# A change to a kernel

A Trainium2 kernel in raw Bass. Each change is traced through the code before it is run; then its result is given, and at the end why.

## The inputs

From the reference program:

~~~python
D_MODEL = 1024
BATCH = 1
SEQ = 512
DEPTH = 2
GRID_W = 64
CTX_LEN = 256
N_MIXERS = 2
EXPAND = 2
D_BRANCH = EXPAND * D_MODEL
FNET_GROUPS = 8
FNET_GROUP_DIM = D_BRANCH // FNET_GROUPS
RET_QK_DIM = 256
RET_HEADS = D_MODEL // RET_QK_DIM
RET_V_DIM = D_BRANCH // RET_HEADS
RET_CHUNK = 128
RET_IN_DIM = 2 * RET_HEADS * RET_QK_DIM + 2 * D_BRANCH
ROPE_BASE = 10000.0
EPS = 1e-6
N_FNET_LAYERS = (DEPTH + 1) // 2
N_RET_LAYERS = DEPTH // 2
kernel_name = 'hybrid_fnet_retention_dit_trunk'
_drawn_inputs = setup_inputs
def setup_inputs(seed: int = 0) -> dict:
    key = jax.random.key(seed)
    ks = jax.random.split(key, 16)
    f32 = jnp.float32
    nrm = lambda k, s: jax.random.normal(k, s, f32)
    return {
        'x': nrm(ks[0], (BATCH, SEQ, D_MODEL)),
        'c': nrm(ks[1], (BATCH, D_MODEL)),
        'ctx': nrm(ks[2], (BATCH, CTX_LEN, D_MODEL)),
        'c_ctx': nrm(ks[3], (D_MODEL,)),
        'norm_g': 1.0 + 0.02 * nrm(ks[4], (DEPTH, D_MODEL)),
        'ada_w': nrm(ks[5], (DEPTH, D_MODEL, 3 * D_MODEL)) * (0.5 * D_MODEL ** -0.5),
        'ada_b': 0.01 * nrm(ks[6], (DEPTH, 3 * D_MODEL)),
        'fnet_w_in': nrm(ks[7], (N_FNET_LAYERS, D_MODEL, 2 * D_BRANCH)) * D_MODEL ** -0.5,
        'fnet_w_out': nrm(ks[8], (N_FNET_LAYERS, D_BRANCH, D_MODEL)) * D_BRANCH ** -0.5,
        'ret_w_in': nrm(ks[9], (N_RET_LAYERS, D_MODEL, RET_IN_DIM)) * D_MODEL ** -0.5,
        'ret_w_out': nrm(ks[10], (N_RET_LAYERS, D_BRANCH, D_MODEL)) * D_BRANCH ** -0.5,
        'ret_decay': (-5.0 - jnp.arange(RET_HEADS, dtype=f32))[None, None, :]
                     + 0.1 * nrm(ks[11], (N_RET_LAYERS, 2, RET_HEADS)),
        'final_g': 1.0 + 0.02 * nrm(ks[12], (D_MODEL,)),
    }
def setup_inputs(seed=0):
    import zlib
    import numpy as np
    out = dict(_drawn_inputs(seed))
    spreads = {}
    factors = {'norm_g': 6.865, 'ada_b': 4.977, 'final_g': 2.888}
    for name, (base, spread) in spreads.items():
        noise = np.random.default_rng([zlib.crc32(name.encode()), seed]).standard_normal(out[name].shape)
        drawn = base * np.exp(spread * noise) if base else spread * noise
        out[name] = __import__('jax').numpy.asarray(drawn.astype(out[name].dtype))
    for name, factor in factors.items():
        out[name] = (out[name] * factor).astype(out[name].dtype)
    return out
~~~

## The kernel

This version passes the check below. Parts that the changes do not touch are left out, as marked.

~~~python
from contextlib import ExitStack
import numpy as np
import concourse.bass as bass
from concourse import mybir
F32 = mybir.dt.float32
F32R = mybir.dt.float32r
I32 = mybir.dt.int32
ALU = mybir.AluOpType
ACT = mybir.ActivationFunctionType
P = 128
D = 1024
KT = D // P
LAT, CTX = 512, 256
TOK = LAT + CTX
TT = TOK // P
DB = 2048
FT = DB // P
GROUPS, GDIM = 8, 256
HEADS, QK, DV = 4, 256, 512
# ... lines 20 to 22 left out
HALF = LAT // 2 + 1
CHALF = CTX // 2 + 1
NF = HALF + CHALF
NB, CB = HALF + 1, CHALF + 1
FEAT_COLS = 2 * P + P + GROUPS
SLOT = 1024
SLOT_ADA0 = 0
SLOT_U = SLOT_ADA0 + 16
SLOT_Z = SLOT_U + 2 * GROUPS
Z_PER = 6
SLOT_OUT0 = SLOT_Z + Z_PER * GROUPS
UNITS = 28
SLOT_KC = SLOT_OUT0 + UNITS
SLOT_HEAD = SLOT_KC + 2
HEAD_PER = 12
SLOT_OUT1 = SLOT_HEAD + HEAD_PER * HEADS
SLOTS = SLOT_OUT1 + 2 * KT
RAW_BUFS = 3
# ... lines 41 to 43 left out
DVE_SHIFT = 5
# ... lines 45 to 47 left out
DOTS = 4 * GROUPS
RING_OUT0, RING_KC = SLOT_OUT0 - DOTS, SLOT_KC - DOTS
# ... lines 50 to 56 left out
SPLIT0 = 6
PHASES = {
# ... lines 59 to 64 left out
PRODUCTS = (
# ... lines 66 to 73 left out
DIFFERENCE = 4
RIGHT = {2: ((0, 1), (1, 1), ALU.subtract), 3: ((1, 0), (0, 0), ALU.subtract),
         4: ((0, 0), (1, 1), ALU.add), 5: ((0, 0), (0, 1), ALU.add), 6: ((1, 0), (1, 1), ALU.add)}
HOMES = (0, 1, 2, 3, 0, 2, 1)
STEPS = [(q, i) for q in (2, 3, 4, 6, 5) for i in range(PAIRS)]
UNIT_STEPS = [[] for _ in range(UNITS)]
for _n in range(len(STEPS)):
# ... lines 81 to 115 stand in the diff
    _, bufs, first, before = PHASES[phase]
    buf = (n + first) % bufs
    return buf, 16 * (before[buf] + n // bufs + 1)
# ... lines 119 to 150 left out
def rope_tables():
# ... lines 152 to 154 left out
    ang = np.concatenate([freqs[:, None] * (pos // GRID_W)[None, :].astype(np.float32),
                          freqs[:, None] * (pos % GRID_W)[None, :].astype(np.float32)], 0)
    return np.ascontiguousarray(np.concatenate([np.cos(ang), np.sin(ang)], 1).astype(np.float32))
# ... lines 158 to 165 stand in the diff
            return ctx.enter_context(nc.sbuf_tensor(name, shape, dt))
        def sem(name):
            return ctx.enter_context(nc.semaphore(name))
        ring = sb("ring", [P, 2, 2, SLOT], F32R)
        hreg = sb("hreg", [P, 4 * KT * NF], F32R)
# ... lines 171 to 174 left out
        raw = sb("raw", [P, RAW_BUFS, SLOT])
        small = sb("small", [P, 96])
        csf = sb("csf", [P, 2 * KT])
        mod_t = sb("mod_t", [P, 4 * CHUNKS, 4])
        dots = sb("dots", [P, 4, 2])
        row_mod = sb("row_mod", [P, DVE_SHIFT, 2])
        mod0 = sb("mod0", [P, 16, 2])
        mod1 = sb("mod1", [P, 32, 2])
        amul = sb("amul", [P, 2, KT, 2])
# ... lines 184 to 189 stand in the diff
        eps = sb("eps", [P, 1])
        dk = sb("dk", [P, 10, 8])
        dki = sb("dki", [P, 8], I32)
        dist = sb("dist", [P, 512 + NF])
        banks = ctx.enter_context(nc.psum_tensor("banks", [P, 8 * 512], F32))
        def bank(b, n=512, off=0, parts=P):
            return banks[0:parts, 512 * b + off:512 * b + off + n]
        def f32(ap):
            return ap.bitcast(F32)
        def one(ap, i):
            return ap[:, bass.ds(i, 1), :].rearrange("p a n -> p (a n)")
        h_hi = hreg[:, 0:KT * TOK].rearrange("p (k t) -> p k t", k=KT)
        h_lo = hreg[:, KT * TOK:2 * KT * TOK].rearrange("p (k t) -> p k t", k=KT)
        xl, xc = xreg[:, 0:KT * LAT], xreg[:, KT * LAT:KT * TOK]
        TAIL = 8192
# ... lines 205 to 208 left out
        rstd_t = gate[:, TAIL + 3328:TAIL + 3328 + TOK]
# ... lines 210 to 212 left out
        tmp_t = gate[:, 0:KT * TOK].rearrange("p (k t) -> p k t", k=KT)
# ... lines 214 to 228 left out
        at = [0]
# ... lines 230 to 234 left out
        for _ in range(2):
# ... lines 236 to 242 left out
        at[0] = 0
# ... lines 244 to 257 left out
        shift0 = dist[:, TOK + 16:TOK + 32].rearrange("p (k v) -> p k v", v=2)
# ... lines 259 to 263 left out
        def ada_slot(t):
            if t in ada_home:
                return ada_home[t], s_ada[t], 16
            buf, landed = raw_at("start", min(t, RAW_BUFS))
# ... lines 268 to 283 left out
        at[0] = 0
# ... lines 285 to 297 left out
        bias0, bias1 = small[:, 40:64], small[:, 64:88]
        decay = small[:, 88:96]
        log_g = dk[:, 9, :]
        s_small, s_feat = sem("small_in"), sem("feat_in")
        s_tok = sem("token_tables_in")
        s_x = [sem(f"x_tokens_in{i}") for i in range(TT)]
        s_raw = [sem(f"raw_in{i}") for i in range(RAW_BUFS)]
        s_ada = {t: sem(f"ada_in{t}") for t in range(SLOT_U) if t not in (0, 1, 2, 9)}
        s_xt, s_rope, s_out = sem("x_columns_in"), sem("rope_in"), sem("out_stored")
# ... lines 307 to 310 left out
        hi_done, split_done, slot_done = sem("hi_done"), sem("split_done"), sem("slot_done")
        csf_done = sem("csf_done")
        tab_hi, tab_lo = sem("table_hi_done"), sem("table_lo_done")
# ... lines 314 to 319 stand in the diff
        mid_s_hi, mid_s_lo = sem("middle_s_hi"), sem("middle_s_lo")
        sum_done, diff_done = sem("fold_sum_done"), sem("fold_diff_done")
# ... lines 322 to 331 left out
        hhi_done, hlo_done = sem("h_hi_done"), sem("h_lo_done")
# ... lines 333 to 337 left out
        scaled, sum_sq_done = sem("x_scaled"), sem("sum_sq_done")
        root_done, rstd_done = sem("root_done"), sem("rstd_done")
# ... lines 340 to 343 left out
        t_vec, t_pool = sem("t_vec"), sem("t_pool")
# ... lines 345 to 355 left out
        osq, oacc, oss = sem("o_sq_done"), sem("o_acc_done"), sem("o_sum_sq_done")
        ohi, olo = sem("o_sum_hi"), sem("o_sum_lo")
# ... lines 358 to 364 stand in the diff
        @block.sync
        def _(sp):
            def load(phase, n, t, skipped=0):
                bufs = PHASES[phase][1]
                buf = raw_at(phase, n)[0]
                sp.wait_ge(split_done, 2 * t + (2 - 2 * bufs + SPLIT0))
                sp.dma_start(raw[:, buf, :], stream[t - skipped]).then_inc(s_raw[buf], 16)
            sp.dma_start(small[:, :], small_in).then_inc(s_small, 16)
            def used(t):
                if START[t] == "P":
                    sp.wait_ge(ada_used, START[:t].count("P") + 1)
                else:
                    sp.wait_ge(early_dot, 2 * START[:t].count("D") + 2)
            def load_start(t):
# ... lines 379 to 383 left out
                dst, landed, _ = ada_slot(t)
# ... lines 385 to 406 left out
            for rows in (near, far, low):
                sp.dma_start(mid_rows_f[rows, :, :],
                             middle_in.rearrange("r (g n) -> r g n", g=GROUPS)).then_inc(s_mid, 16)
            sp.dma_start(mid_w_f, middle_w_in.rearrange("p (k g) -> p k g", k=KT)).then_inc(s_mid, 16)
# ... lines 411 to 415 left out
            with sp.Fori(0, GROUPS) as j:
                for n in range(Z_PER):
                    load("z", n, Z_PER * j + (SLOT_Z + n))
            for n, (u, second) in enumerate(RAW_USES):
                buf, _ = MIX_FIRST[u, second]
                if n < RAW_BUFS:
# ... lines 422 to 432 stand in the diff
                for n in range(HEAD_PER):
                    load("head", n, HEAD_PER * h + (SLOT_HEAD + n), UNITS)
            with sp.Fori(0, KT) as j:
                for n in range(2):
                    load("out1", n, 2 * j + (SLOT_OUT1 + n), UNITS)
            for h, own in enumerate(POOL_TILES):
                c = slice(LAT // 2 * h, LAT // 2 * (h + 1))
                for i, (a, b) in enumerate(SCALED[h]):
                    sp.wait_ge(out_vec, 2 * h + i + 1)
                    sp.dma_start(out[a:b].rearrange("m p t -> p m t")[:, :, c],
                                 x3[:, a:b, c]).then_inc(s_out, 16)
                    if h == 0 and i == 0:
                        sp.wait_ge(out_pool, own)
# ... lines 446 to 449 left out
        def _(pool):
# ... lines 451 to 503 left out
            def fold_sum(n):
                buf, landed = raw_at("u", n)
# ... lines 506 to 510 left out
            def fold_diff(n):
                buf, landed = raw_at("u", n)
# ... lines 513 to 542 left out
            def gate_group(p):
                for half in range(2):
# ... lines 545 to 553 left out
                    for a, b, lo, size in ((0, HALF, 0, HALF), (HALF, LAT, HALF - 2, -1),
                                           (LAT, LAT + CHALF, HALF, CHALF),
                                           (LAT + CHALF, TOK, NF - 2, -1)):
                        if size > 0:
                            y = y3[:, p, o + lo:o + lo + size]
                        else:
                            y = y3[:, p, n + lo:n + lo - (b - a):-1]
# ... lines 561 to 580 stand in the diff
                if n >= 2:
                    pool.wait_ge(blo, n - 1)
# ... lines 583 to 593 stand in the diff
                               nyq_p[GROUPS - 1:GROUPS, :]).then_inc(s_row, 16)
            pool.wait_ge(gated, 8 * (GROUPS - 1))
            pool.wait_ge(gated_vec, 8)
            pool.dma_start(xl, x_lat).then_inc(s_xl2, 16)
# ... lines 598 to 604 stand in the diff
                if u == 19:
                    break
            pool.wait_ge(blo, len(STEPS))
            pool.iota(dist[:, 0:896], pattern=[[1, 896]], base=-384, channel_multiplier=-1,
                      allow_small_or_imprecise_dtypes=True).then_inc(dist_set, 1)
# ... lines 610 to 617 stand in the diff
                pool.tensor_tensor(tmp_t[:, k, LAT:TOK], tmp_t[:, k, LAT:TOK], rstd_t[:, LAT:TOK],
                                   ALU.mult).then_inc(t_pool, 1)
            pool.wait_ge(rstd_done, 2)
            for k in (2, 5):
                pool.wait_ge(scaled, SUMS_OF.index((k, 0)) + 1)
# ... lines 623 to 637 left out
            def head(h, first):
                if not first:
                    norm_head(h - 1)
                def sums(n):
# ... lines 642 to 666 left out
        def _(act):
            def hi(phase, n, r, i=0, per=0, halves=(0, 1)):
                buf, landed = raw_at(phase, n)
# ... lines 670 to 687 left out
            def x_root(t):
# ... lines 689 to 692 left out
                act.activation(tok_rstd[:, t:t + 1], tok_ss[:, t:t + 1], ACT.Sqrt, scale=1.0 / D,
                               bias=eps[:, :]).then_inc(tok_root, 1)
# ... lines 695 to 701 left out
            act.activation(x_tok[:, 0, :], x_tok[:, 0, :], ACT.Copy,
                           scale=tok_rstd[:, 0:1]).then_inc(xa_done, 1)
# ... lines 704 to 709 left out
            act.activation(x_tok[:, 4, :], x_tok[:, 4, :], ACT.Copy,
                           scale=tok_rstd[:, 4:5]).then_inc(xa_done, 1)
# ... lines 712 to 714 left out
            for a, b in ((0, 2 * NB), (2 * NB, DFT_COLS)):
                act.activation(tables[0][:, a:b], xreg[:, FEAT_COLS + a:FEAT_COLS + b],
                               ACT.Copy).then_inc(tab_hi, 1)
            act.activation(odd_row, xreg[:, FEAT_COLS + DFT_COLS:TABLE_COLS], ACT.Copy).then_inc(tab_hi, 1)
# ... lines 719 to 722 left out
            for k in range(KT):
# ... lines 724 to 729 stand in the diff
                if k == 2:
# ... lines 731 to 733 left out
            act.activation(feat[0], xreg[:, 0:FEAT_COLS], ACT.Copy).then_inc(feat_hi, 1)
            act.wait_ge(s_mid, 64)
            act.activation(mid_rows, mid_rows_f, ACT.Copy).then_inc(mid_hi, 1)
            act.wait_ge(mid_zero, 2)
            act.activation(mid_w_set[:, :, 0:2, :], mid_w_f.unsqueeze(2).to_broadcast([P, KT, 2, GROUPS]),
                           ACT.Copy).then_inc(mid_hi, 1)
# ... lines 740 to 746 left out
            def copy_q(g):
                act.wait_ge(f_done, g + 1)
                act.wait_ge(ds_done, 2 * g + 2)
                act.activation(q_f, bank(5, NF), ACT.Copy).then_inc(q_copied, 1)
# ... lines 751 to 753 left out
            for g in range(GROUPS):
# ... lines 755 to 760 left out
                    fold_hi(2 * g + 3)
# ... lines 762 to 767 stand in the diff
                    act.activation(mid_s[near, :], banks[near, 512 * MID_BANK:512 * MID_BANK + NF],
                                   ACT.Copy).then_inc(mid_s_hi, 1)
                    act.activation(mid_far[far, :], banks[far, 512 * MID_BANK:512 * MID_BANK + NF],
                                   ACT.Copy).then_inc(mid_s_hi, 1)
                    act.activation(mid_s[low, :], banks[low, 512 * MID_BANK:512 * MID_BANK + NF],
                                   ACT.Copy).then_inc(mid_s_hi, 1)
                    act.wait_ge(rstd_row_mm, 1)
                    act.activation(rstd0, banks[:, 4 * 512:4 * 512 + TOK], ACT.Copy).then_inc(rstd_row, 1)
            act.wait_ge(slot_done, 2 * SLOT_Z + DONE0)
            for k in range(KT):
                act.wait_ge(h_made, 2 * k + 2)
                act.activation(h_hi[:, k, :], tmp_t[:, k, :], ACT.Copy).then_inc(hhi_done, 1)
                if k == 1:
                    hi("z", 1, SLOT_Z + 1, halves=(1,))
                    u_hi(GROUPS - 1)
# ... lines 783 to 798 stand in the diff
                    act.wait_ge(gated, 8 * 4)
                if split is not None:
                    act.wait_ge(gated, 8 * split + 8)
                    for half in range(2):
                        act.activation(right_at(half, split, 0),
                                       one(gate0[:, :, MIX * half:MIX * half + MIX], 2 * split + half),
                                       ACT.Copy).then_inc(ghi, 1)
# ... lines 806 to 841 left out
            def x1_part(i):
                m, v = SUMS_OF[i]
                a, b, x = ((0, LAT, x3), (LAT, TOK, xc3))[v]
                act.wait_ge(mixed, part_ready(i))
                act.wait_ge(acc_done, i + 3)
                act.activation(sq_t[:, i % 2, a:b], x[:, m, :], ACT.Square).then_inc(sq_done, 1)
                act.activation(tmp_t[:, m, a:b], x[:, m, :], ACT.Copy,
                               scale=amul[:, 1, m, v:v + 1]).then_inc(scaled, 1)
            for u in range(1, UNITS):
# ... lines 851 to 855 left out
                if u == 20:
                    act.wait_ge(mods, 2)
                    act.wait_ge(bsum, len(STEPS))
                    act.wait_ge(glo, FT)
# ... lines 860 to 865 stand in the diff
                else:
# ... lines 867 to 878 stand in the diff
            x1_part(14)
            for k in range(5, KT):
                h1_hi(k, 1, LAT, TOK)
            hi("kc", 1, RING_KC + 1)
            x1_part(15)
            act.wait_ge(sum_sq_done, 2)
            act.activation(tok_rms, bank(0, 4), ACT.Sqrt, scale=1.0 / D,
                           bias=eps[:, :]).then_inc(root_done, 1)
# ... lines 887 to 904 left out
            def o_root(h, b=2):
                act.wait_ge(oss, h + 1)
                act.activation(head_rstd, bank(b), ACT.Sqrt, scale=1.0 / DV,
                               bias=eps[:, :]).then_inc(oroot, 1)
# ... lines 909 to 1035 left out
        def _(dve):
# ... lines 1037 to 1041 left out
            def lo(phase, n, r, halves=(0, 1)):
                buf = raw_at(phase, n)[0]
                for a in halves:
                    c = slice(a * SLOT // 2, (a + 1) * SLOT // 2)
                    dve.wait_ge(hi_done, 2 * r + (a + 1))
                    dve.tensor_tensor(ring[:, n % 2, 1, c], raw[:, buf, c],
                                      f32(ring[:, n % 2, 0, c]), ALU.subtract).then_inc(split_done, 1)
# ... lines 1049 to 1083 left out
            def add_bias(mod, raw_mod, bias, n):
                link(dve.tensor_tensor(mod, raw_mod, bias.unsqueeze(2).to_broadcast([P, n, 2]), ALU.add))
# ... lines 1086 to 1120 left out
            def early(t):
                src, s_landed, landed = ada_slot(t)
# ... lines 1123 to 1125 left out
                for v in range(2):
                    dve.wait_ge(early_dot, 2 * d + v)
                    dve.tensor_tensor_reduce(out=dot_out, in0=src, in1=cond_rows[:, v, :],
                                             scale=1.0, scalar=0.0, op0=ALU.mult, op1=ALU.add,
# ... lines 1130 to 1142 left out
            def pe_columns(b):
                return bank(b).rearrange("p (j n) -> p j n", j=4)[:, :, 0:2]
# ... lines 1145 to 1149 left out
            for v, tokens in ((0, LAT), (1, CTX)):
                dve.tensor_scalar(fmul[:, :, v], amul[:, 0, :, v], float(tokens ** -0.5), None,
                                  ALU.mult).then_inc(f_scaled, 1)
            dve.wait_ge(f_scaled, 2)
            def transform_lo(k):
# ... lines 1155 to 1175 stand in the diff
                                  ALU.subtract).then_inc(shift_done, 1)
            early(KT)
            for k in range(KT):
                transform_lo(k)
                if k < DVE_SHIFT - 1:
                    early(12 + k)
# ... lines 1182 to 1195 stand in the diff
            dve.tensor_tensor(mid_w_set[:, :, 2, :], mid_w_f, f32(mid_w_set[:, :, 0, :]),
                              ALU.subtract).then_inc(mid_lo, 1)
            dve.wait_ge(rest_done, 1)
            dve.reciprocal(dk[:, 4, :], dk[:, 4, :]).then_inc(rest_done, 1)
            def u_lo(g):
                for kind in range(2):
                    dve.wait_ge(u_hi_done, 2 * g + kind + 1)
                    dve.tensor_tensor(u_s[g % 2][1][:, kind, :], bank(u_bank(g, kind), NF),
                                      f32(u_s[g % 2][0][:, kind, :]),
                                      ALU.subtract).then_inc(u_lo_done, 1)
# ... lines 1206 to 1219 left out
            for g in range(GROUPS):
# ... lines 1221 to 1233 left out
                if g == 0:
                    dve.wait_ge(mid_s_hi, 3)
                    dve.tensor_tensor(mid_s[far, :], banks[far, 512 * MID_BANK:512 * MID_BANK + NF],
                                      f32(mid_far[far, :]), ALU.subtract).then_inc(mid_s_lo, 1)
            for k in range(KT):
                dve.wait_ge(hhi_done, k + 1)
                dve.tensor_tensor(h_lo[:, k, :], tmp_t[:, k, :], f32(h_hi[:, k, :]),
                                  ALU.subtract).then_inc(hlo_done, 1)
                if k == 1:
                    lo("z", 1, SLOT_Z + 1, halves=(1,))
                    u_lo(GROUPS - 1)
# ... lines 1245 to 1256 stand in the diff
                    dve.wait_ge(early_dot, 2 * DVE_SHIFT)
                    dve.wait_ge(mod_zero, 1)
# ... lines 1259 to 1319 left out
            def evict(u):
                q, i = divmod(u, 4)
                if q == 0:
                    dve.wait_ge(slot_done, 2 * RING_OUT0 + 7 + i // 2 + DONE0)
                else:
                    dve.wait_ge(slot_done, 2 * (RING_OUT0 + u) + (2 + DONE0))
                    dve.wait_ge(mixed, mixed_by(u - 4))
                src = mix_bank(u)
                for r, half, sign in PRODUCTS[q][1]:
                    m, factor = 2 * i + r, mod1 if sign > 0 else minus
                    if half == 0:
                        pieces = ((x3[:, m, 0:MIX], src, 0),)
                    else:
                        pieces = ((x3[:, m, MIX:LAT], src[:, 0:LAT - MIX], 0),
                                  (xc3[:, m, :], src[:, LAT - MIX:], 1))
                    for x, product, v in pieces:
                        dve.scalar_tensor_tensor(out=x, in0=product, scalar=factor[:, m, v:v + 1], in1=x,
                                                 op0=ALU.mult, op1=ALU.add).then_inc(mixed, 1)
            def add_square(i):
                m, v = SUMS_OF[i]
                a, b = ((0, LAT), (LAT, TOK))[v]
                dve.wait_ge(sq_done, i + 1)
# ... lines 1342 to 1353 stand in the diff
                if u == 2:
                    group_lo(GROUPS - 1)
# ... lines 1356 to 1363 left out
                for v in EVICT_AT.get(u, ()):
                    evict(v)
                if u == 20:
# ... lines 1367 to 1392 stand in the diff
            evict(27)
            lo("kc", 1, RING_KC + 1)
            dve.wait_ge(acc_done, 2 * KT + 3)
            dve.sem_inc(acc_done, 1)
            dve.wait_ge(root_done, 2)
# ... lines 1398 to 1610 left out
        def _(pe):
# ... lines 1612 to 1789 left out
            def unit(u):
# ... lines 1791 to 1795 left out
                for k in range(PAIRS):
                    if k % 4 == 0:
                        split(SLOT_OUT0 + u, k // 4)
                    if i == 0:
                        if q == 1:
                            pe.wait_ge(glo, 2 * k + 2)
                        else:
                            pe.wait_ge(blo, STEPS.index((q, k)) + 1)
                    last = mm3(mix_bank(u), part_of(u % 2, P * k), (right(q, k, 0), right(q, k, 1)),
# ... lines 1805 to 1811 stand in the diff
                pe.wait_ge(acc_done, 2 * KT)
                pe.matmul(bank(5, CTX), ones[:, :], acc_t[:, LAT:TOK], start=True,
                          stop=True).then_inc(sum_sq_done, 1)
# ... lines 1815 to 1863 left out
            def head(h, first=False):
                at = lambda s: HEAD_PER * h + (SLOT_HEAD + s)
# ... lines 1866 to 1985 left out
def pairs(w, rows, cols):
    part = w[rows][:, cols]
    return [part[4 * P * i:4 * P * (i + 1)].reshape(4, P, 2 * P).transpose(1, 0, 2).reshape(P, SLOT)
            for i in range(len(rows) // (4 * P))]
def mixing(w):
    def block(place, i, k):
# ... lines 1992 to 2003 stand in the diff
    feats = [np.concatenate([GDIM * g + i, GDIM * g + np.where(i == 0, P, GDIM - i)])
             for g in range(GROUPS)]
    def group(g):
        first = fnet_in[:, GDIM * g:GDIM * g + P]
        mirrored = np.concatenate([np.zeros((D, 1), np.float32),
# ... lines 2009 to 2012 left out
        layer, first = c // 6, 512 * (c % 6)
# ... lines 2014 to 2018 left out
        slots.append(mtile(ada_w[0], cols) if START[t] == "P" else ada_w[0][:, cols].T)
# ... lines 2020 to 2030 left out
    order = np.concatenate(feats)
    def output(w):
        found = pairs(w, np.arange(DB), np.arange(2 * P))
# ... lines 2034 to 2041 left out
    for h in range(HEADS):
        halves = np.concatenate([QK * h + x1, QK * h + x1 + quarter])
# ... lines 2044 to 2055 left out
def kernel(x, c, ctx, c_ctx, norm_g, ada_w, ada_b, fnet_w_in, fnet_w_out, ret_w_in, ret_w_out,
# ... lines 2057 to 2069 left out
    stream, mix = weight_stream(ada_w, fnet_w_in[0], fnet_w_out[0], ret_w_in[0], ret_w_out[0])
    arrays = {
        "x_lat": transposed(x[0]),
        "x_ctx": transposed(ctx[0]),
        "x_rows": mirrored(x[0], ctx[0]),
        "small_in": np.concatenate([columns(c[0]), columns(c_ctx), columns(norm_g[0]),
                                    columns(norm_g[1]), columns(final_g), columns(ada_b[0]),
                                    columns(ada_b[1]),
# ... lines 2078 to 2084 stand in the diff
        "rope_in": rope_tables(),
    }
    arrays = {n: np.ascontiguousarray(a) for n, a in arrays.items()}
# ... lines 2088 to 2093 stand in the diff
~~~

## The check

Each version is built for the chip and then run in the instruction-level simulator with its race detector on. The run must end, and the outputs must be finite and agree with the reference within bounds. A version can fail by a data race, a semaphore race, a deadlock, NaN or inf, wrong values, a read of memory that it has not written, or a refusal by the build. The simulator fills memory that was never written with NaN and refuses most reads of bytes that still belong to an earlier tile.

## Change 1, to the kernel above

~~~diff
--- before.py
+++ after.py
@@ -81,35 +81,32 @@
     UNIT_STEPS[3 + 2 * (_n // 5) + (_n % 5) // 2 - (_n % 5 == 4)].append(_n)
 FIRST_ORDER = [(i, k) for part in (range(6), range(6, PAIRS)) for i in range(4) for k in part]
 MIX_BANKS = (6, 7, 0, 1, 2, 3, 4, 5)
-EVICT_AT = {5: (0, 1), 6: (2, 3, 4), 7: (5,), **{_u: (_u - 2,) for _u in range(8, UNITS)}}
+EVICT_AT = {5: (0, 1), 6: (2, 3, 4), 7: (5,), **{_u: (_u - 2,) for _u in range(8, 20)}, 20: (18, 19),
+            **{_u: (_u - 1,) for _u in range(21, UNITS)}}
 SUMS_OF = ([(m, 1) for m in range(0, KT, 2)] + [(m, v) for m in range(1, KT, 2) for v in range(2)]
            + [(m, 0) for m in range(0, KT, 2)])
-PARTS_AT = {20: (0, 1), 21: (2, 3), 23: (4, 5), 24: (6, 7), 25: (8, 9), 26: (10, 11), 27: (12,)}
+PARTS_AT = {20: (0, 1), 21: (2, 3), 22: (4, 5), 23: (6, 7), 24: (8, 9), 25: (10, 11), 26: (12,)}
 def mixed_by(u):
     return sum(1 + half for v in range(u + 1) for _, half, _ in PRODUCTS[v // 4][1])
 def part_ready(i):
     m, v = SUMS_OF[i]
     return mixed_by((8 if v else 24) + m // 2 if m % 2 == 0 else 20 + m // 2)
-def two_slots(u):
-    return len(PRODUCTS[u // 4][0]) == 2
 RAW_USES = [(u, second) for u in range(UNITS) for second in range(1 + (u // 4 == DIFFERENCE))]
 def mix_raw():
-    count, added, first, full = [23, 23, 22], [0] * RAW_BUFS, {}, {}
+    count, first = [23, 23, 22], {}
     for n, (u, second) in enumerate(RAW_USES):
         buf = (n + 2) % RAW_BUFS
         count[buf] += 1
         first[u, second] = buf, 16 * count[buf]
-        if not second:
-            added[buf] += two_slots(u) and u // 4 != DIFFERENCE
-            full[u] = buf, 16 * added[buf]
-    return first, full, count
-MIX_FIRST, MIX_FULL, _COUNT = mix_raw()
+    return first, count
+MIX_FIRST, _COUNT = mix_raw()
 _KC_FIRST = (len(RAW_USES) + 2) % RAW_BUFS
 PHASES["kc"] = (SLOT_KC, 3, _KC_FIRST, tuple(_COUNT))
 _COUNT = [c + ((b - _KC_FIRST) % RAW_BUFS < 2) for b, c in enumerate(_COUNT)]
 PHASES["head"] = (SLOT_HEAD, 3, (_KC_FIRST + 2) % RAW_BUFS, tuple(_COUNT))
 PHASES["out1"] = (SLOT_OUT1, 2, 0, tuple(c + HEAD_PER * HEADS // RAW_BUFS for c in _COUNT))
-MIX_SLOTS = [(u, j) for u in range(UNITS) for j in range(len(PRODUCTS[u // 4][0]))]
+SUMMED = [q for q in range(7) if len(PRODUCTS[q][0]) == 2 and q != DIFFERENCE]
+PLAIN = [use for use in RAW_USES if use[0] // 4 not in SUMMED]
 def u_bank(g, kind):
     return 7 - kind if g == 0 else 2 * (g % 2) + kind
 def raw_at(phase, n):
@@ -158,8 +155,8 @@
 DFT_COLS = 4 * NB + 2 * CB
 TABLE_COLS = FEAT_COLS + DFT_COLS + NB
 HF_PARTS = ((0, 0, 0, HALF), (1, HALF, NB, CHALF))
-def build(nc, x_lat, x_ctx, x_rows, small_in, cond_in, stream, mix_in, tables_in, middle_in,
-          middle_w_in, rope_in, out):
+def build(nc, x_lat, x_ctx, x_rows, small_in, cond_in, stream, mix_in, first_in, second_in, tables_in, middle_in,
+          middle_w_in, rope_in, sums, out):
     ctx = ExitStack()
     with ctx:
         def sb(name, shape, dt=F32):
@@ -184,6 +181,7 @@
         fmul = sb("fmul", [P, KT, 2])
         dc = sb("dc", [P, KT, 2])
         minus = sb("minus", [P, KT, 2])
+        base0 = sb("base0", [P, KT, 2])
         ones_r = sb("ones", [P, P], F32R)
         ones = ones_r[:, :].bitcast(F32)
         ident = sb("ident", [P, P])
@@ -314,6 +312,7 @@
         feat_hi, feat_lo = sem("feat_hi_done"), sem("feat_lo_done")
         ada_used, early_dot, row_shift = sem("ada_slot_used"), sem("early_dot_done"), sem("row_shift")
         f_scaled = sem("transform_factor")
+        base_done, end_shift = sem("shift_base_done"), sem("later_shift")
         xa_done, pair_done = sem("x_half_scaled"), sem("x_folded")
         s_mid, mid_zero = sem("middle_in"), sem("middle_zeroed")
         mid_hi, mid_lo, mid_mm = sem("middle_w_hi"), sem("middle_w_lo"), sem("middle_mm")
@@ -358,7 +357,8 @@
         oroot, orstd, onorm, ogated = (sem("o_root_done"), sem("o_rstd_done"), sem("o_norm_done"),
                                        sem("o_gated"))
         mix_sum, gated_vec, mixed = sem("mix_weights_diff"), sem("gated_by_vector"), sem("mix_added")
-        s_added = [sem(f"mix_added_in{i}") for i in range(RAW_BUFS)]
+        s_copied = [sem(f"first_blocks_{j}_copied") for j in range(len(SUMMED))]
+        s_summed = [sem(f"blocks_{j}_summed") for j in range(len(SUMMED))]
         bsum, bhi, blo = sem("right_sum"), sem("right_hi"), sem("right_lo")
         gained, out_vec, out_pool = sem("gained"), sem("out_vec"), sem("out_pool")
         block = ctx.enter_context(nc.Block())
@@ -422,11 +422,15 @@
                     sp.wait_ge(split_done, 2 * (SLOT_OUT0 - RAW_BUFS + n) + 2 + SPLIT0)
                 else:
                     v, was_second = RAW_USES[n - RAW_BUFS]
-                    if was_second:
-                        sp.wait_ge(mix_sum, 2 * (v - 4 * DIFFERENCE) + 2)
-                    else:
-                        sp.wait_ge(split_done, 2 * (SLOT_OUT0 + v) + 2 + SPLIT0)
-                sp.dma_start(raw[:, buf, :], mix_in[MIX_SLOTS.index((u, second))]).then_inc(s_raw[buf], 16)
+                    halves = 1 + was_second if v // 4 == DIFFERENCE else 2
+                    sp.wait_ge(split_done, 2 * (SLOT_OUT0 + v) + halves + SPLIT0)
+                if u // 4 in SUMMED:
+                    j = SUMMED.index(u // 4)
+                    sp.wait_ge(s_summed[j], 16)
+                    src = sums[4 * j + u % 4]
+                else:
+                    src = mix_in[PLAIN.index((u, second))]
+                sp.dma_start(raw[:, buf, :], src).then_inc(s_raw[buf], 16)
             for n in range(2):
                 load("kc", n, SLOT_KC + n, UNITS)
             with sp.Fori(0, HEADS) as h:
@@ -561,20 +565,17 @@
                         g = gate0[:, f, a:b]
                         z = z_tmp[:, f - 12, a:b] if f >= 12 else g
                         pool.tensor_tensor(g, y, z, ALU.mult).then_inc(gated, 1)
-            def add_weights(u):
-                if u < UNITS and two_slots(u) and u // 4 != DIFFERENCE:
-                    buf, landed = MIX_FIRST[u, 0]
-                    pool.wait_ge(s_raw[buf], landed)
-                    pool.dma_start(raw[:, buf, :], mix_in[MIX_SLOTS.index((u, 1))],
-                                   accum_op=ALU.add).then_inc(s_added[buf], 16)
+            def add_weights(j):
+                pool.wait_ge(s_copied[j], 16)
+                pool.dma_start(sums[4 * j:4 * j + 4], second_in[4 * j:4 * j + 4],
+                               accum_op=ALU.add, max_dma_last_dim=8192).then_inc(s_summed[j], 16)
             def subtract_weights(u):
                 if u // 4 == DIFFERENCE:
-                    (a, a_landed), (b, b_landed) = MIX_FIRST[u, 0], MIX_FIRST[u, 1]
-                    pool.wait_ge(s_raw[a], a_landed)
-                    pool.wait_ge(s_raw[b], b_landed)
-                    for c in (slice(0, SLOT // 2), slice(SLOT // 2, SLOT)):
-                        pool.tensor_tensor(raw[:, a, c], raw[:, a, c], raw[:, b, c],
-                                           ALU.subtract).then_inc(mix_sum, 1)
+                    for h in range(2):
+                        buf, landed = MIX_FIRST[u, h]
+                        pool.wait_ge(s_raw[buf], landed)
+                        pool.tensor_tensor(raw[:, buf, 0:SLOT // 2], raw[:, buf, 0:SLOT // 2],
+                                           raw[:, buf, SLOT // 2:], ALU.subtract).then_inc(mix_sum, 1)
             def sum_right(n):
                 q, i = STEPS[n]
                 (r0, h0), (r1, h1), op = RIGHT[q]
@@ -583,11 +584,11 @@
                 pool.tensor_tensor(right_sum[n % 2], gate0[:, 2 * i + r0, MIX * h0:MIX * h0 + MIX],
                                    gate0[:, 2 * i + r1, MIX * h1:MIX * h1 + MIX], op).then_inc(bsum, 1)
             for p in range(GROUPS - 2):
+                if p < len(SUMMED):
+                    add_weights(p)
                 gate_group(p)
-            add_weights(0)
             pool.wait_ge(dot_done, GROUPS)
             gate_group(GROUPS - 2)
-            add_weights(1)
             pool.wait_ge(gated_vec, 4)
             for i in range(2):
                 pool.dma_start(y3[0:1, GROUPS - 1, NF * i:NF * i + NF],
@@ -598,7 +599,6 @@
             pool.dma_start(xc, x_ctx).then_inc(s_xc2, 16)
             pool.wait_ge(s_row, 32 * GROUPS)
             for u in range(UNITS):
-                add_weights(u + 2)
                 subtract_weights(u + 1)
                 for n in UNIT_STEPS[u]:
                     sum_right(n)
@@ -610,8 +610,6 @@
             pool.wait_ge(bsum, len(STEPS))
             pool.wait_ge(glo, FT)
             pool.dma_start(gate[:, TAIL + 1536:TAIL + 2560], rope_in).then_inc(s_rope, 16)
-            for u in range(20, UNITS):
-                add_weights(u + 2)
             pool.wait_ge(rstd_done, 1)
             for k in range(KT):
                 pool.wait_ge(scaled, SUMS_OF.index((k, 1)) + 1)
@@ -724,6 +722,14 @@
                 act.wait_ge(dft_done, k + 1)
                 b = 2 * (k % 3)
                 src = banks[:, 512 * b:512 * b + 1024].rearrange("p (i n) -> p i n", i=2)
+                if k < DVE_SHIFT:
+                    act.activation(dc[:, k, :], src[:, 0, 0:NB + 1:NB], ACT.Copy).then_inc(row_shift, 1)
+                else:
+                    act.wait_ge(base_done, 2)
+                    for v in range(2):
+                        act.activation(shift0[:, k, v:v + 1], src[:, 0, NB * v:NB * v + 1], ACT.Identity,
+                                       scale=fmul[:, k, v:v + 1],
+                                       bias=base0[:, k, v:v + 1]).then_inc(end_shift, 1)
                 for v, a, o, n in HF_PARTS:
                     act.activation(hf_pair[0][:, :, k, a:a + n], src[:, :, o:o + n], ACT.Copy,
                                    scale=fmul[:, k, v:v + 1]).then_inc(hf_hi, 1)
@@ -762,6 +768,8 @@
                 else:
                     hi("z", 0, SLOT_Z)
                     hi("z", 1, SLOT_Z + 1, halves=(0,))
+                if 1 <= g <= len(SUMMED):
+                    act.dma_start(sums[4 * g - 4:4 * g], first_in[4 * g - 4:4 * g]).then_inc(s_copied[g - 1], 16)
                 if g == 0:
                     act.wait_ge(mid_mm, 1)
                     act.wait_ge(mid_zero, 3)
@@ -783,16 +791,18 @@
                 if k == 2:
                     copy_q(GROUPS - 2)
             def mix_hi(u):
-                buf, landed = MIX_FIRST[u, 0]
-                act.wait_ge(s_raw[buf], landed)
-                if two_slots(u) and u // 4 != DIFFERENCE:
-                    act.wait_ge(s_added[buf], MIX_FULL[u][1])
                 for a in range(2):
                     c = slice(a * SLOT // 2, (a + 1) * SLOT // 2)
                     if u // 4 == DIFFERENCE:
+                        buf, _ = MIX_FIRST[u, a]
+                        src = raw[:, buf, 0:SLOT // 2]
                         act.wait_ge(mix_sum, 2 * (u - 4 * DIFFERENCE) + a + 1)
+                    else:
+                        buf, landed = MIX_FIRST[u, 0]
+                        src = raw[:, buf, c]
+                        act.wait_ge(s_raw[buf], landed)
                     act.wait_ge(slot_done, 2 * (RING_OUT0 + u) + (a + 1 - 4 + DONE0))
-                    act.activation(ring[:, u % 2, 0, c], raw[:, buf, c], ACT.Copy).then_inc(hi_done, 1)
+                    act.activation(ring[:, u % 2, 0, c], src, ACT.Copy).then_inc(hi_done, 1)
             def gates(jj, q, split=None, first=False, last=False, tail=False):
                 j = 2 * jj + q
                 if tail:
@@ -860,6 +870,10 @@
                     act.activation(dk[:, 1, 0:1], eps[:, :], ACT.Sqrt).then_inc(warm, 1)
                 for i in PARTS_AT.get(u, ()):
                     x1_part(i)
+                if u == 26:
+                    act.wait_ge(sum_sq_done, 1)
+                    act.activation(rstd_t[:, LAT:TOK], bank(5, CTX), ACT.Sqrt, scale=1.0 / D,
+                                   bias=eps[:, :]).then_inc(root_done, 1)
             def h1_hi(k, v, a, b):
                 if v == 0 and k not in (2, 5):
                     act.wait_ge(t_vec, [0, 1, 3, 4, 6, 7].index(k) + 1)
@@ -867,12 +881,9 @@
                     act.wait_ge(t_pool, KT + (2, 5).index(k) + 1 if v == 0 else k + 1)
                 act.activation(h_hi[:, k, a:b], tmp_t[:, k, a:b], ACT.Identity,
                                bias=mod1[:, 8 + k, v:v + 1]).then_inc(hhi_done, 1)
-            act.wait_ge(sum_sq_done, 1)
-            act.activation(rstd_t[:, LAT:TOK], bank(5, CTX), ACT.Sqrt, scale=1.0 / D,
-                           bias=eps[:, :]).then_inc(root_done, 1)
-            x1_part(13)
             for k in range(3):
                 h1_hi(k, 1, LAT, TOK)
+            x1_part(13)
             hi("kc", 0, RING_KC)
             for k in range(3, 5):
                 h1_hi(k, 1, LAT, TOK)
@@ -1155,21 +1166,32 @@
                 dve.wait_ge(hf_hi, 2 * k + 2)
                 b = 2 * (k % 3)
                 src = banks[:, 512 * b:512 * b + 1024].rearrange("p (i n) -> p i n", i=2)
-                dve.tensor_copy(dc[:, k, :], src[:, 0, 0:NB + 1:NB]).then_inc(row_shift, 1)
                 for v, a, o, n in HF_PARTS:
                     dve.scalar_tensor_tensor(out=hf_pair[1][:, :, k, a:a + n], in0=src[:, :, o:o + n],
                                              scalar=fmul[:, k, v:v + 1],
                                              in1=f32(hf_pair[0][:, :, k, a:a + n]), op0=ALU.mult,
                                              op1=ALU.subtract).then_inc(hf_lo, 1)
-            def add_shift(a, b):
-                ends = slice(0, HALF + 1, HALF)
-                k = slice(a, b)
-                dve.wait_ge(row_shift, b)
+            def shift_base():
+                k = slice(DVE_SHIFT, KT)
+                dve.wait_ge(ada_used, 2 * KT - DVE_SHIFT)
+                add_bias(mod0[:, k, :], pe_columns(7)[:, 0:KT - DVE_SHIFT, :], bias0[:, k],
+                         KT - DVE_SHIFT)
+                for v, tokens in ((0, LAT), (1, CTX)):
+                    dve.tensor_scalar(base0[:, k, v], mod0[:, k, v], float(np.sqrt(tokens)), None,
+                                      ALU.mult).then_inc(base_done, 1)
+            def row_shifts():
+                k = slice(0, DVE_SHIFT)
+                dve.wait_ge(early_dot, 2 * DVE_SHIFT)
+                add_bias(mod0[:, k, :], row_mod[:, :, :], bias0[:, k], DVE_SHIFT)
+                dve.wait_ge(row_shift, DVE_SHIFT)
                 link(dve.tensor_tensor(shift0[:, k, :], dc[:, k, :], fmul[:, k, :], ALU.mult))
                 for v, tokens in ((0, LAT), (1, CTX)):
                     link(dve.scalar_tensor_tensor(out=shift0[:, k, v], in0=mod0[:, k, v],
                                                   scalar=float(np.sqrt(tokens)), in1=shift0[:, k, v],
                                                   op0=ALU.mult, op1=ALU.add))
+            def add_shift(a, b):
+                ends = slice(0, HALF + 1, HALF)
+                k = slice(a, b)
                 dve.wait_ge(hf_lo, 2 * b)
                 link(dve.tensor_copy(hf[0][0][:, k, ends], shift0[:, k, :]))
                 dve.tensor_tensor(hf[1][0][:, k, ends], shift0[:, k, :], f32(hf[0][0][:, k, ends]),
@@ -1182,14 +1204,13 @@
                 if k == 4:
                     fold_lo(0)
                 if k == 5:
-                    dve.wait_ge(early_dot, 2 * DVE_SHIFT)
-                    add_bias(mod0[:, 0:DVE_SHIFT, :], row_mod[:, :, :], bias0[:, 0:DVE_SHIFT], DVE_SHIFT)
-                    dve.wait_ge(ada_used, 2 * KT - DVE_SHIFT)
-                    add_bias(mod0[:, DVE_SHIFT:KT, :], pe_columns(7)[:, 0:KT - DVE_SHIFT, :],
-                             bias0[:, DVE_SHIFT:KT], KT - DVE_SHIFT)
-                    add_shift(0, KT // 2)
+                    row_shifts()
+                    add_shift(0, DVE_SHIFT)
+                if k == KT - DVE_SHIFT:
+                    shift_base()
             fold_lo(1)
-            add_shift(KT // 2, KT)
+            dve.wait_ge(end_shift, 2 * (KT - DVE_SHIFT))
+            add_shift(DVE_SHIFT, KT)
             dve.wait_ge(feat_hi, 1)
             dve.tensor_tensor(feat[1], xreg[:, 0:FEAT_COLS], f32(feat[0]), ALU.subtract).then_inc(feat_lo, 1)
             dve.wait_ge(mid_hi, 2)
@@ -1245,12 +1266,15 @@
                 if k == 2:
                     sum_diff(GROUPS - 2)
             def mix_lo(u):
-                buf, _ = MIX_FIRST[u, 0]
                 for a in range(2):
                     c = slice(a * SLOT // 2, (a + 1) * SLOT // 2)
+                    if u // 4 == DIFFERENCE:
+                        src = raw[:, MIX_FIRST[u, a][0], 0:SLOT // 2]
+                    else:
+                        src = raw[:, MIX_FIRST[u, 0][0], c]
                     dve.wait_ge(hi_done, 2 * (RING_OUT0 + u) + (a + 1))
-                    dve.tensor_tensor(ring[:, u % 2, 1, c], raw[:, buf, c],
-                                      f32(ring[:, u % 2, 0, c]), ALU.subtract).then_inc(split_done, 1)
+                    dve.tensor_tensor(ring[:, u % 2, 1, c], src, f32(ring[:, u % 2, 0, c]),
+                                      ALU.subtract).then_inc(split_done, 1)
             def gates(jj, q, split=None, first=False, last=False):
                 j = 2 * jj + q
                 if first:
@@ -1342,12 +1366,29 @@
                 dve.wait_ge(acc_done, i + 4)
                 dve.tensor_tensor(acc_t[:, a:b], acc_t[:, a:b], sq_t[:, i % 2, a:b],
                                   ALU.add).then_inc(acc_done, 1)
+            def h1_norm(k):
+                if k < KT and k not in (2, 5):
+                    dve.wait_ge(scaled, SUMS_OF.index((k, 0)) + 1)
+                    dve.tensor_tensor(tmp_t[:, k, 0:LAT], tmp_t[:, k, 0:LAT], bank(2),
+                                      ALU.mult).then_inc(t_vec, 1)
+            def h1_low(k, v, a, b):
+                dve.wait_ge(hhi_done, KT * (2 - v) + k + 1)
+                dve.scalar_tensor_tensor(out=h_lo[:, k, a:b], in0=tmp_t[:, k, a:b],
+                                         scalar=mod1[:, 8 + k, v:v + 1], in1=f32(h_hi[:, k, a:b]),
+                                         op0=ALU.add, op1=ALU.subtract).then_inc(hlo_done, 1)
             gate_last(0)
             for u in range(1, UNITS):
-                if u == 27:
+                if u == 26:
                     add_square(10)
                     add_square(11)
                 mix_lo(u)
+                if u == 26:
+                    dve.wait_ge(root_done, 1)
+                    dve.reciprocal(rstd_t[:, LAT:TOK], rstd_t[:, LAT:TOK]).then_inc(rstd_done, 1)
+                if u == 27:
+                    add_square(12)
+                    for k in range(3):
+                        h1_low(k, 1, LAT, TOK)
                 if u == 1:
                     gate_last(1)
                     group_lo(GROUPS - 2)
@@ -1367,26 +1408,10 @@
                     dve.wait_ge(bsum, len(STEPS))
                     dve.wait_ge(glo, FT)
                     dve.memset(acc_t, 0.0).then_inc(acc_done, 1)
-                for i in {21: (0, 1), 22: (2, 3), 24: (4, 5), 25: (6, 7), 26: (8, 9)}.get(u, ()):
+                for i in {21: (0, 1), 22: (2, 3), 23: (4, 5), 24: (6, 7), 25: (8, 9)}.get(u, ()):
                     add_square(i)
-            def h1_norm(k):
-                if k < KT and k not in (2, 5):
-                    dve.wait_ge(scaled, SUMS_OF.index((k, 0)) + 1)
-                    dve.tensor_tensor(tmp_t[:, k, 0:LAT], tmp_t[:, k, 0:LAT], bank(2),
-                                      ALU.mult).then_inc(t_vec, 1)
-            def h1_low(k, v, a, b):
-                dve.wait_ge(hhi_done, KT * (2 - v) + k + 1)
-                dve.scalar_tensor_tensor(out=h_lo[:, k, a:b], in0=tmp_t[:, k, a:b],
-                                         scalar=mod1[:, 8 + k, v:v + 1], in1=f32(h_hi[:, k, a:b]),
-                                         op0=ALU.add, op1=ALU.subtract).then_inc(hlo_done, 1)
-            add_square(12)
-            dve.wait_ge(root_done, 1)
-            dve.reciprocal(rstd_t[:, LAT:TOK], rstd_t[:, LAT:TOK]).then_inc(rstd_done, 1)
+            lo("kc", 0, RING_KC)
             add_square(13)
-            for k in range(3):
-                h1_low(k, 1, LAT, TOK)
-            lo("kc", 0, RING_KC)
-            evict(26)
             for k in range(3, KT):
                 h1_low(k, 1, LAT, TOK)
             add_square(14)
@@ -1805,7 +1830,7 @@
                                k == 0, k == PAIRS - 1)
                     if k % 4 == 3:
                         last.then_inc(slot_done, 1)
-                    if u == 26 and k == 4:
+                    if u == 25 and k == 4:
                         ctx_sum()
             def ctx_sum():
                 pe.wait_ge(mixed, mixed_by(23))
@@ -1992,12 +2017,16 @@
         r, c = place
         row, column = P * (2 * k + c), P * (2 * i + r)
         return w[row:row + P, column:column + P]
-    found = []
-    for u, j in MIX_SLOTS:
-        q, i = divmod(u, 4)
+    def slot(q, i, j):
         order = FIRST_ORDER[8 * i:8 * i + 8] if q == 0 else [(i, k) for k in range(PAIRS)]
-        found.append(np.concatenate([block(PRODUCTS[q][0][j], *at) for at in order], 1))
-    return np.stack(found)
+        return np.concatenate([block(PRODUCTS[q][0][j], *at) for at in order], 1)
+    def half_each(q, i, h):
+        c = slice(SLOT // 2 * h, SLOT // 2 * (h + 1))
+        return np.concatenate([slot(q, i, 0)[:, c], slot(q, i, 1)[:, c]], 1)
+    plain = [half_each(u // 4, u % 4, h) if u // 4 == DIFFERENCE else slot(u // 4, u % 4, 0)
+             for u, h in PLAIN]
+    return [np.stack(plain)] + [np.stack([slot(q, i, j) for q in SUMMED for i in range(4)])
+                                for j in range(2)]
 def weight_stream(ada_w, fnet_in, fnet_out, ret_in, ret_out):
     i = np.arange(P)
     all_rows = np.arange(D)
@@ -2078,7 +2107,9 @@
                                     np.broadcast_to(ret_decay[0].reshape(1, 8), (P, 8))], 1),
         "cond_in": np.stack([c[0], c_ctx]),
         "stream": stream,
-        "mix_in": mix,
+        "mix_in": mix[0],
+        "first_in": mix[1],
+        "second_in": mix[2],
         "tables_in": dft_tables(),
         "middle_in": middle_table(),
         "middle_w_in": fnet_w_in[0][:, P:DB:GDIM].reshape(KT, P, GROUPS).transpose(1, 0, 2).reshape(P, -1),
@@ -2088,6 +2119,7 @@
     nc = bacc.Bacc("TRN2", target_bir_lowering=False, num_devices=1)
     args = [nc.dram_tensor(n, a.shape, F32, kind="ExternalInput").ap() for n, a in arrays.items()]
     out = nc.dram_tensor("out", (KT, P, LAT), F32, kind="ExternalOutput").ap()
-    build(nc, *args, out)
+    sums = nc.dram_tensor("sums", arrays["first_in"].shape, F32).ap()
+    build(nc, *args, sums, out)
     result = run_bass_kernel_spmd(nc, [arrays], core_ids=[0]).results[0]["out"]
     return result.reshape(D, LAT).T.reshape(1, LAT, D)
~~~

### Trace

1. Hunks in order.
 - Tables: `EVICT_AT`, `PARTS_AT`, `mix_raw`; `MIX_FULL` and `MIX_SLOTS` go; `SUMMED` and `PLAIN` arrive.
 - Signature: `first_in`, `second_in`, `sums`.
 - SBUF `base0` (64 bytes per partition); semaphores `base_done`, `end_shift`, `s_copied`, `s_summed`; `s_added` goes.
 - SP: raw reuse waits and sources. Pool: DRAM accumulates; subtraction by halves.
 - ACT: `dc` and `shift0` written in the transform loop; DRAM copies; `mix_hi`; context root moved to u=26.
 - DVE: `shift_base`, `row_shifts`, `add_shift(0,5)` and `(5,8)`, `mix_lo`, tail order. PE: `ctx_sum` at u=25.
 - Host packing.

2. Are the DRAM sums ordered? ACT writes four blocks of `sums` at `g = j+1`, `.then_inc(s_copied[j], 16)`. Pool does `pool.wait_ge(s_copied[j], 16)`, accumulates, and increments `s_summed[j]`. SP does `sp.wait_ge(s_summed[j], 16)` before reading `sums[4*j + u % 4]`. The Trainium skill's DMA page says nothing orders two DMAs except the full completion count, and that an accumulate must wait for an earlier access of its bytes. Each link here waits for 16 on a semaphore used once. Every byte is written by the copy before it is read. Ordered.

3. Can pool's new wait close a cycle? `add_weights(p)` sits before `gate_group(p)` and needs ACT at g=p+1. Pool has then finished group p-1. A cycle would need ACT at g≤p+1 to wait for group p's gating. No printed ACT line there does so: `copy_q` waits `f_done` and `ds_done`, and the `gated` waits stand in a later function. Lines 755 to 760 are left out. No cycle in what is printed. `PRODUCTS` is left out too, but `SUMMED` excludes q=4, so it has at most six entries, within p<6 and g<8.

4. The accumulate names 4x128x1024 floats once each on the Pool queue, which the DMA page requires for accumulation. `max_dma_last_dim=8192` bounds its runs; whether that counts bytes is not printed.

5. Raw slots. `RAW_USES` is still 32 entries, and `count` still adds one per use, so `MIX_FIRST` thresholds and the `kc`, `head` and `out1` bases do not move.
 Reuse in the difference units: n=16,17 are unit 16; 18,19 unit 17; 20,21 unit 18. Load n=19 replaces (16,0): `halves = 1`, so it waits for the first split half of unit 16. `mix_lo` half 0 reads `MIX_FIRST[u,0]` and half 1 reads `MIX_FIRST[u,1]`, so one half releases the first buffer. n=20 replaces (16,1) and waits for two.
 The split follows `hi_done`, which follows `mix_sum`, so Pool and ACT reads are over as well.

6. Does the subtraction compute the same? `half_each` packs [slot0 half h | slot1 half h] in 1024 columns; Pool leaves the difference in columns 0:512 of buffer h. ACT waits `mix_sum` at 2(u-16)+a+1, and both readers use that range. Unit 17's subtraction, issued in Pool's u=16 trip, needs n=19, hence unit 16's first split; that needs `subtract_weights(16)`, issued one trip earlier. No cycle. The last call is u+1=20, which does nothing.

7. Does any two-slot unit lose a wait? `mix_hi` now waits `s_raw[buf]` at `landed` for ordinary units, and the load itself carries the sum. `PLAIN.index((u, second))` covers q=4 with both halves and the single-slot products. Argument order in `arrays` matches `build`, then `sums, out`.

8. Shifts. For k<5 ACT writes `dc[:, k, :]` from columns 0 and 258, as DVE did. For k=5..7 ACT writes `shift0 = src*fmul + base0`, with `base0 = mod0*sqrt(tokens)`; the old two instructions give the same. Scale and bias are [P,1] operands, legal for an ACTIVATE, with PSUM in and SBUF out. `NB*v` selects 0 or 258, matching `HF_PARTS`.

9. Who orders `base0`? DVE's two writes increment `base_done` to 2, and ACT waits 2 at k=5. `end_shift` reaches 2x3=6, and DVE waits 6. `row_shift` reaches 5, and `row_shifts` waits 5. `shift_done` still gets two increments, the first now covering five k instead of four: a superset.
 The bank reads by ACT come before its `hf_hi` increments for that k; DVE's `hf_lo` follows them. A PE wait on `hf_lo` therefore also covers them; PE's transform lines are left out.

10. Could `shift_base` at k=3 deadlock? It waits `ada_used` at 11, formerly awaited at k=5. With DVE past `transform_lo(3)`, the three bank pairs let PE run through k=6. The last `early`, `early(15)`, precedes `shift_base` in the same trip. ACT reaches k=5 needing only `base_done`, not a later DVE step. `START` and PE's order are left out, so this stays the least visible place. Bank 7 is read earlier than before, which only widens its distance from `u_bank(0, 0)` = 7.

11. Eviction coverage: 0 to 5 as before, 6 to 17 at u=8 to 19, 18 and 19 at 20, 20 to 26 at 21 to 27, then `evict(27)`. Each once. At u=21, `evict(20)` needs PE unit 20, whose split came in trip 20.

12. Square schedule. `add_square(j)` leaves `acc_done` at j+5; `x1_part(i)` waits i+3.
 - ACT 22, part 4: `mixed_by(20)` from DVE 21; count 7 from `add_square(2)` in DVE 22, which needs `mix_hi(22)`, already issued.
 - ACT 25, part 10: `mixed_by(23)` from DVE 24; count 13 from `add_square(8)` in DVE 25.
 - ACT 26, part 12: `mixed_by(24)` from DVE 25; count 15 from `add_square(10)`, placed before `mix_lo(26)`.

 PE at unit 25, k=4 waits `mixed_by(23)` and 16; 16 follows `add_square(11)`, at the head of DVE 26. DVE 25 before it needs only PE unit 24. No cycle.

13. Is the context sum complete, and is bank 5 free? The v=1 indices are 0 to 3, 5, 7, 9, 11, so 16 covers them. Index 12 writes columns 0:LAT, disjoint from PE's `acc_t[:, LAT:TOK]`. `mix_bank` is left out; if it cycles `MIX_BANKS`, unit 23 holds bank 5, evicted by the wait, and 25 to 27 use 7, 0, 1.

14. Root and tail. ACT 26 issues `mix_hi(26)`, then waits `sum_sq_done`; DVE 26 waits `root_done` after `mix_lo(26)`. Pool then has `rstd_done` 1 and `scaled` up to 12. ACT's `h1_hi(0..2)` feed DVE 27's `h1_low`. Part 13 needs `evict(25)` (DVE 26) and count 16. `hi("kc", 0)` precedes DVE's `lo`. Part 14 needs `evict(26)`, before that `lo`, and count 17 from `add_square(12)`. Part 15 needs `evict(27)` and count 18. All forward.
 Do the earlier `rstd_t` and `h_hi` writes overrun operands of units 24 to 27? The earlier order also wrote them without waiting for unit 27, and those operands serve all of q=6, so the exposure is not new.

15. Forecast: no fault follows from the printed lines. The riskiest new access is the read of `sums`, closed by `sp.wait_ge(s_summed[j], 16)`; the least visible is the earlier `ada_used` wait, with `early(15)` ahead of it. A pass is expected, with a hang as the leading alternative.

Verdict before the run: it passes the check (chance of passing: 80 in 100).

### Result

The version passed the check. It also gave the right result on a Trainium2 chip.

## Why change 1 passed

A near version failed with a semaphore race:

~~~text
SemaphoreRace: Pool (I-719) waits for semaphore $242 first_blocks_copied >= 16, which can be met by Activation (I-1213) (incremented it to 16) and also by Activation (I-1272) (incremented it to 64): on hardware the wait may pass after either.
~~~

From that version to this one:

~~~diff
--- before.py
+++ after.py
@@ -358,5 +358,6 @@
                                        sem("o_gated"))
         mix_sum, gated_vec, mixed = sem("mix_weights_diff"), sem("gated_by_vector"), sem("mix_added")
-        s_copied, s_summed = sem("first_blocks_copied"), sem("blocks_summed")
+        s_copied = [sem(f"first_blocks_{j}_copied") for j in range(len(SUMMED))]
+        s_summed = [sem(f"blocks_{j}_summed") for j in range(len(SUMMED))]
         bsum, bhi, blo = sem("right_sum"), sem("right_hi"), sem("right_lo")
         gained, out_vec, out_pool = sem("gained"), sem("out_vec"), sem("out_pool")
@@ -426,5 +427,5 @@
                 if u // 4 in SUMMED:
                     j = SUMMED.index(u // 4)
-                    sp.wait_ge(s_summed, 16 * (j + 1))
+                    sp.wait_ge(s_summed[j], 16)
                     src = sums[4 * j + u % 4]
                 else:
@@ -566,7 +567,7 @@
                         pool.tensor_tensor(g, y, z, ALU.mult).then_inc(gated, 1)
             def add_weights(j):
-                pool.wait_ge(s_copied, 16 * (j + 1))
+                pool.wait_ge(s_copied[j], 16)
                 pool.dma_start(sums[4 * j:4 * j + 4], second_in[4 * j:4 * j + 4],
-                               accum_op=ALU.add, max_dma_last_dim=8192).then_inc(s_summed, 16)
+                               accum_op=ALU.add, max_dma_last_dim=8192).then_inc(s_summed[j], 16)
             def subtract_weights(u):
                 if u // 4 == DIFFERENCE:
@@ -769,5 +770,5 @@
                     hi("z", 1, SLOT_Z + 1, halves=(0,))
                 if 1 <= g <= len(SUMMED):
-                    act.dma_start(sums[4 * g - 4:4 * g], first_in[4 * g - 4:4 * g]).then_inc(s_copied, 16)
+                    act.dma_start(sums[4 * g - 4:4 * g], first_in[4 * g - 4:4 * g]).then_inc(s_copied[g - 1], 16)
                 if g == 0:
                     act.wait_ge(mid_mm, 1)
~~~

The riskiest place is the chain through DRAM `sums`: ACT copies four blocks, Pool accumulates onto them, SP loads the result. It holds because every group j has its own pair, `s_copied[j]` and `s_summed[j]`. Each receives one DMA's increment of 16, and `pool.wait_ge(s_copied[j], 16)` and `sp.wait_ge(s_summed[j], 16)` demand all of it.

The near version put every copy on one `s_copied` and waited for `16 * (j + 1)`. The message names the result: Pool's wait for 16 can be met by the Activation DMA that brought the count to 16 or by the one that brought it to 64. No printed wait makes one copy's start depend on an earlier copy's completion.

The deciding rule stands in the message and in the Trainium skill's DMA page: completion is not FIFO per issuing engine, and a later DMA's early increments can fill the count of an earlier one, so DMAs that can be in flight together and are awaited one by one need separate semaphores. Pool could then accumulate onto blocks whose copy has not landed, and that page says such a write can be lost. The near version on a chip: not run. The message does not name the shared `s_summed`; its failure is not shown.

The trace in hindsight. The forecast was right. Step 2 decided it: "waits for 16 on a semaphore used once" is exactly what the near version lacked, though the step did not spell out what a shared count would do. Recounted: the reuse at n=19 and 20, the 11 on `ada_used`, the eviction list, and the `acc_done` counts 7, 13, 15 to 18 all agree. Steps 3, 9, 10 and 13 leaned on left-out lines. Step 4 left the unit of `max_dma_last_dim` open. Step 14 closed the overwrite of unit 24 to 27 operands by appeal to the earlier order. The pass shows no hang or race reported in the simulator for these; the chip run gave the right result.

To carry over. When a change issues several DMAs whose completions another engine awaits one by one, check that each DMA that can be in flight with another has its own semaphore, or that something waits for the earlier before the later starts.
